# A change to a kernel

A Trainium2 kernel in Tile for eight cores. Each change is traced through the code before it is run; then its result is given, and at the end why.

## The inputs

From the reference program:

~~~python
D_MODEL = 2048
BATCH = 1
SEQ = 256
DEPTH = 1
MIX_WIDTH = D_MODEL
POOL_WIDTH = MIX_WIDTH // 2
RWKV_WIDTH = MIX_WIDTH - POOL_WIDTH
POOL_WINDOWS = (2, 4, 8, 16)
N_POOL_GROUPS = len(POOL_WINDOWS)
POOL_GROUP = POOL_WIDTH // N_POOL_GROUPS
HEAD_SIZE = 64
N_RWKV_HEADS = RWKV_WIDTH // HEAD_SIZE
D_DECAY_LORA = 64
D_AAA_LORA = 64
D_MV_LORA = 32
D_GATE_LORA = 160
D_FF = 4 * D_MODEL
D_PLE = 256
NORM_EPS = 1e-6
GN_EPS = 64e-5
SHIFT_WIDTH = 3 * RWKV_WIDTH + D_DECAY_LORA + D_AAA_LORA + D_GATE_LORA
IN_WIDTH = POOL_WIDTH + SHIFT_WIDTH
kernel_name = "hymba_pool_rwkv7_hybrid"
_drawn_inputs = setup_float32
def setup_float32(seed: int = 0) -> dict:
    key = jax.random.key(0)
    ks = iter(jax.random.split(key, 40))
    f32 = jnp.float32
    def nrm(shape, scale):
        return jax.random.normal(next(ks), shape, f32) * scale
    def unif(shape, lo, hi):
        return jax.random.uniform(next(ks), shape, f32, minval=lo, maxval=hi)
    L, Lm1, D, R = DEPTH, DEPTH - 1, D_MODEL, RWKV_WIDTH
    return {
        "x": nrm((BATCH, SEQ, D), 1.0),
        "p": nrm((DEPTH, BATCH, SEQ, D_PLE), 1.0),
        "attn_norm": 1.0 + nrm((L, D), 0.02),
        "w_in": nrm((L, D, IN_WIDTH), D ** -0.5),
        "mu_shift": unif((L, SHIFT_WIDTH), 0.0, 1.0),
        "w_vres_dn": nrm((Lm1, D, D_MV_LORA), D ** -0.5),
        "mu_vres": unif((Lm1, D_MV_LORA), 0.0, 1.0),
        "v0": nrm((Lm1, R), 0.5),
        "v_up": nrm((Lm1, D_MV_LORA, R), D_MV_LORA ** -0.5),
        "pool_w": nrm((L, N_POOL_GROUPS, POOL_GROUP, POOL_GROUP), POOL_GROUP ** -0.5),
        "pool_scale": 0.5 + nrm((L, POOL_WIDTH), 0.1),
        "w0": unif((L, R), -4.0, 1.0),
        "w_up": nrm((L, D_DECAY_LORA, R), D_DECAY_LORA ** -0.5),
        "a0": nrm((L, R), 0.3),
        "a_up": nrm((L, D_AAA_LORA, R), D_AAA_LORA ** -0.5),
        "g_up": nrm((L, D_GATE_LORA, R), D_GATE_LORA ** -0.5),
        "k_k": 0.85 + nrm((L, R), 0.05),
        "k_a": 1.0 + nrm((L, R), 0.05),
        "r_k": nrm((L, N_RWKV_HEADS, HEAD_SIZE), 0.1),
        "gn_g": 1.0 + nrm((L, R), 0.02),
        "gn_b": nrm((L, R), 0.02),
        "w_out": nrm((L, MIX_WIDTH, D), MIX_WIDTH ** -0.5),
        "mlp_norm": 1.0 + nrm((L, D), 0.02),
        "w_ffn_up": nrm((L, D, D_FF), D ** -0.5),
        "w_ffn_down": nrm((L, D_FF, D), D_FF ** -0.5),
        "ple_norm": 1.0 + nrm((L, D), 0.02),
        "w_ple_gate": nrm((L, D, D), D ** -0.5),
        "w_ple_proj": nrm((L, D_PLE, D), D_PLE ** -0.5),
        "final_norm": 1.0 + nrm((D,), 0.02),
    }
def setup_float32(seed=0):
    import zlib
    import numpy as np
    out = dict(_drawn_inputs(seed))
    spreads = {}
    factors = {'attn_norm': 3.654,
     'k_k': 47.686,
     'k_a': 2.773,
     'gn_g': 155.484,
     'gn_b': 165.842,
     'mlp_norm': 10.407,
     'ple_norm': 200.0,
     'final_norm': 20.332,
     'p': 8.0,
     'pool_scale': 6.216,
     'w_ple_gate': 8.0,
     'w_ple_proj': 8.0}
    for name, (base, spread) in spreads.items():
        noise = np.random.default_rng([zlib.crc32(name.encode()), seed]).standard_normal(out[name].shape)
        drawn = base * np.exp(spread * noise) if base else spread * noise
        out[name] = __import__('jax').numpy.asarray(drawn.astype(out[name].dtype))
    for name, factor in factors.items():
        out[name] = (out[name] * factor).astype(out[name].dtype)
    return out
def setup_inputs():
    return {k: jnp.asarray(v).astype(jnp.bfloat16) for k, v in setup_float32(0).items()}
~~~

## The kernel

This version passes the check below. Parts that the changes do not touch are left out, as marked.

~~~python
import math
import ml_dtypes
import numpy as np
import concourse.bass as bass
from concourse import mybir
ALL = ("core_a", "core_b", "hbm")
AF = mybir.ActivationFunctionType
OP = mybir.AluOpType
BF = mybir.dt.bfloat16
F32 = mybir.dt.float32
def input_shard_spec():
    spec = {
        "w_out": (None, None, ALL),
        "w_ffn_up": (None, None, ALL),
        "w_ffn_down": (None, ALL, None),
        "w_ple_gate": (None, None, ALL),
        "w_ple_proj": (None, None, ALL),
        "pool_w": (None, ("core_a", "core_b"), None, "hbm"),
        "r_k": (None, ALL, None),
        "final_norm": (ALL,),
    }
    for n in ("pool_scale", "w0", "a0", "k_k", "k_a", "gn_g", "gn_b", "mlp_norm", "ple_norm"):
# ... lines 23 to 42 left out
_MN = ["us", "ui", "u16", "l16", "u32", "l32", "l64", "i64"]
def _const_pack():
    ms = _masks()
    ident = np.eye(128, dtype=np.float32)
    bo = np.kron(np.eye(2), np.ones((64, 64))).astype(np.float32)
    p = np.arange(128)
    blk4 = (p[:, None] // 4 == p[None, :] // 4).astype(np.float32)
    tm = (p[:, None] == 4 * np.arange(32)[None, :]).astype(np.float32)
    hsel = np.kron(np.eye(2), np.ones((64, 1))).astype(np.float32)
    parts = [ident, blk4, tm, hsel, bo, np.ones((128, 128), np.float32)] + [ms[n] for n in _MN]
    return np.concatenate(parts, 1).astype(ml_dtypes.bfloat16)
def _pool_mats():
    out = np.zeros((4, 256, 256), np.float32)
    for gi, win in enumerate((2, 4, 8, 16)):
        for t in range(256):
            lo = max(0, t - win + 1)
            out[gi, lo:t + 1, t] += 1.0 / min(t + 1, win)
            out[gi, t, t] -= 1.0
    return out.astype(ml_dtypes.bfloat16)
def _lora_coefs():
    co = np.zeros((288, 4), np.float32)
    co[0:64] = (0, 0, 1, 1)
    co[64:128] = (1, 0, 0, 1)
    co[128:] = (0, 0, 0.5, 0.5)
    return co.reshape(8, 36, 4)
def kernel(tc, ins, outs):
    nc = tc.nc
    G8 = [list(range(8))]
    NCH, C = 4, 64
    with tc.sbuf_pool(name="sb", bufs=1) as sb, tc.psum_pool(name="pp", bufs=1) as pp:
        cnt = [0]
        def T(shape, dt=BF, name=None, tag=None):
            cnt[0] += 1
            if name is None and tuple(shape)[1:] == (256,) and dt == F32:
                return sb.tile(shape, dt, name=f"t{cnt[0]}", tag="tf", bufs=7)
            if name is None and tuple(shape) == (128, 4, 64) and dt == BF:
                return sb.tile(shape, dt, name=f"t{cnt[0]}", tag="m4", bufs=16)
            if name is None and tuple(shape) == (128, 4, 128) and dt == F32:
                return sb.tile(shape, dt, name=f"t{cnt[0]}", tag="rl", bufs=2)
            if tag is not None:
                return sb.tile(shape, dt, name=name, tag=tag, bufs=1)
            return sb.tile(shape, dt, name=name or f"t{cnt[0]}")
        def PS(dt=F32):
            cnt[0] += 1
            t = pp.tile([128, 512], F32, name=f"ps{cnt[0]}", tag="ps", bufs=7)
            return t[:] if dt == F32 else t[:].bitcast(BF)
        V, A, PE = nc.vector, nc.scalar, nc.tensor
# ... lines 90 to 104 left out
        with tc.collective(replica_groups=G8, shared_outs=[s[:] for s in shared], sems=26) as cc, tc.manual_schedule():
            semi = [0]
            def send(dst, src, pat="R p f -> S p R f", kind="repeat"):
                i = semi[0]
                semi[0] += 1
                inc = cc.remote_dma_broadcast_einops(dst, src, remote_sem=cc.sems[i], **{kind: pat})
                cc.wait_inc(cc.sems[i], inc, acquire=[dst])
            x = ins["x"]
            w_in = ins["w_in"]
            SY = nc.sync
            GP = nc.gpsimd
# ... lines 116 to 119 left out
            NC_ = _const_pack().shape[1]
# ... lines 121 to 123 left out
            warm = sb.tile([128, 512], BF, name="warm", tag="rl", bufs=2)
# ... lines 125 to 131 left out
            def addrow(eng, sv, name, ap, n=1, w=128):
                o = nrow.get(id(sv), 0)
                rows[name] = (sv, o)
                eng.dma_start(out=sv[o:o + n, 0:w], in_=ap)
                nrow[id(sv)] = o + n
            xown = T([128, 512], name="xown")
            def xload(eng, q):
                eng.dma_start(out=xs[:, q], in_=xv[:, :, q * 512:(q + 1) * 512])
# ... lines 140 to 156 left out
            def lwd(src, o, i, lo, hi):
                SY.dma_start(out=lw[o:o + hi - lo, i, :], in_=src[lo:hi, :])
            ws = {}
            def wsec(nm, base, hf):
                if nm not in ws:
                    ws[nm] = {"k": x2w[:, 0], "r": x2w[:, 1]}.get(nm) if nm != "v" else T([128, 16, 128], name="wv", tag="wv")
                src = w_in[0, hf * 1024:(hf + 1) * 1024, bass.ds(psy * 128 + base, 128)]
                SY.dma_start(out=ws[nm][:, hf * 8:(hf + 1) * 8, :], in_=src.rearrange("(k p) c -> p k c", p=128))
            wp = T([128, 16, 256], name="wp", tag="wp")
            def wpd(q):
                src = w_in[0, q * 512:(q + 1) * 512, bass.ds((psy // 2) * 256, 256)]
                SY.dma_start(out=wp[:, q * 4:(q + 1) * 4, :], in_=src.rearrange("(k p) c -> p k c", p=128))
            wo = T([128, 16, 256], name="wo", tag="wo2")
            def wod(q):
                SY.dma_start(out=wo[:, q * 4:q * 4 + 4, :], in_=ins["w_out"][0, q * 512:(q + 1) * 512, :].rearrange("(k p) c -> p k c", p=128))
# ... lines 172 to 186 left out
            def wvd(q):
                src = w_in[0, q * 512:(q + 1) * 512, bass.ds(psy * 128 + 3072, 128)]
                SY.dma_start(out=gate_v[:, q * 4:(q + 1) * 4, :], in_=src.rearrange("(k p) c -> p k c", p=128))
# ... lines 190 to 197 left out
            def mb(n, k=2):
                return mk[n].unsqueeze(1).to_broadcast([128, k, 64])
            wps = pp.tile([128, 512], F32, name="wps", tag="wps", bufs=1)
            zer = T([128, 128], name="zer")
            V.memset(zer[:], 0.0)
            def keepwarm(n, w=4):
                for _ in range(n):
                    PE.matmul(wps[:, 0:w * 128], lhsT=zer[:], rhs=zer[:].unsqueeze(1).to_broadcast([128, w, 128]), start=True, stop=True)
# ... lines 206 to 219 left out
            def rsq(out, ssq, scale, eps, n, k=1):
                m = T([n, k], F32)
                V.tensor_scalar(m[:], ssq, scale, eps, OP.mult, OP.add)
                GP.tensor_tensor(out, m[:], nhalf[0:n, 0:k], OP.pow)
# ... lines 224 to 228 left out
            def zl_mm(q):
                for kt in range(4 * q, 4 * q + 4):
                    PE.matmul(zl_p[0:36, 0:256], lhsT=wl[:, kt, :], rhs=xT[:, kt, :], start=kt == 0, stop=kt == 15)
            rown = T([128, 1], F32, name="rown")
            an = T([128, 16], F32, name="an")
            blkf = sb.tile([128, 128], F32, name="blkf", tag="rl", bufs=2)
            identf = T([128, 128], F32, name="identf")
            tps = {}
            def xtr(q):
                tps[q] = [PS(BF).rearrange("p (k t) -> p k t", k=4) for _ in range(2)]
                for k in range(4):
                    for a in range(2):
                        PE.transpose(tps[q][k // 2][:, k % 2, a * 128:(a + 1) * 128], xs[:, q, a, k * 128:(k + 1) * 128], ident)
            def xev(q):
                for k in range(4):
                    kt = q * 4 + k
                    if k < 2:
                        V.tensor_scalar(xT[:, kt, :], tps[q][0][:, k, :], an[:, kt:kt + 1], None, OP.mult)
                    else:
                        A.activation(xT[:, kt, :], tps[q][1][:, k % 2, :], AF.Copy, scale=an[:, kt:kt + 1])
# ... lines 249 to 268 left out
            def unpack(sv, name, act=False):
                sv_p = PS(BF)
                PE.transpose(sv_p[:, 0:32], sv[:], ident[0:32, 0:32])
                sc = T([128, 32], F32, name=name)
                if act:
                    A.activation(sc[:], sv_p[:, 0:32], AF.Copy)
                else:
                    V.tensor_copy(sc[:], sv_p[:, 0:32])
                scs[id(sv)] = sc
            def col(n, j=0, p=128):
                sv, o = rows[n]
                return scs[id(sv)][0:p, o + j:o + j + 1]
# ... lines 281 to 291 left out
            def zmm(wt, n, zp, kts=range(16)):
                for kt in kts:
                    PE.matmul(zp[0:n, 0:256], lhsT=wt[:, kt, :], rhs=xT[:, kt, :], start=kt == 0, stop=kt == 15)
            def shift(nm, zp, n, mucol, outs_, deng, rbv=None):
                zc = zcs[nm]
                if zp is not None:
                    V.tensor_tensor(zc[:, 1:257], zp[0:n, 0:256], rb[0:n, :] if rbv is None else rbv, OP.mult)
                df = T([n, 256], F32)
                deng.tensor_tensor(df[:], zc[:, 0:256], zc[:, 1:257], OP.subtract)
                for o in outs_:
                    V.scalar_tensor_tensor(o, df[:], mucol, zc[:, 1:257], OP.mult, OP.add)
# ... lines 303 to 348 left out
            wpos = [0]
            def wuload(n):
                for i in range(wpos[0], min(wpos[0] + n, 16)):
                    cb, q = i // 4, i % 4
                    if i == wpos[0]:
                        V.memset(wu[0:1, q * 4, cb * 256:cb * 256 + 1], 0.0)
                    SY.dma_start(out=wu[:, q * 4:q * 4 + 4, cb * 256:cb * 256 + 256],
                                 in_=ins["w_ffn_up"][0, q * 512:(q + 1) * 512, cb * 256:cb * 256 + 256].rearrange("(k p) c -> p k c", p=128))
                wpos[0] += n
            unpack(svB, "scB", True)
            hw0, ha0, hka, omka = (T([128, 1], F32) for _ in range(4))
            GP.tensor_scalar(hw0[:], col("w0"), 0.5, None, OP.mult)
            GP.tensor_scalar(ha0[:], col("a0"), 0.5, None, OP.mult)
            GP.tensor_scalar(hka[:], col("ka"), 0.5, None, OP.mult)
            GP.tensor_scalar(omka[:], col("ka"), -0.5, 1.0, OP.mult, OP.add)
            k_ = T([128, 256], F32, name="k_")
            shift("k", None, 128, col("muk"), [k_[:]], V)
            kks = T([128, 256], name="kks", tag="kks")
            A.activation(kks[:], k_[:], AF.Square, scale=col("kk"))
            kk0 = T([128, 256], F32)
            V.tensor_scalar(kk0[:], k_[:], col("kk"), None, OP.mult)
            r_p = PS()
            zmm(ws["r"], 128, r_p)
            zr = zcs["r"]
            def lora(pairs, p, o):
                for n, (i, r) in enumerate(pairs):
                    PE.matmul(p[:, o:o + 256], lhsT=lw[:, i, :], rhs=lall[:, r, :], start=n == 0, stop=n == len(pairs) - 1)
# ... lines 376 to 383 left out
            rnt = T([128, 4], F32, name="rnt")
            GP.tensor_tensor(rnt[:], knm[:], nhalf[:], OP.pow)
            H2 = [slice(0, 128), slice(128, 256)]
            HS = (slice(0, 64), slice(64, 128))
            e5 = -0.5 * math.exp(-0.5)
            def F128(dt=F32):
                cnt[0] += 1
                return sb.tile([128, 128], dt, name=f"f{cnt[0]}", tag="f128", bufs=8)
            def M2(n=2, name=None, dt=BF):
                cnt[0] += 1
                if name:
                    return sb.tile([128, n, 64], dt, name=name)
                return sb.tile([128, n, 64], dt, name=f"m{cnt[0]}", tag=f"m2_{n}", bufs=18 if n == 2 else 8)
            def c2(ap):
                return ap.rearrange("p (c s) -> p c s", c=2)
            def PS3(n):
                return PS()[:, 0:64 * n].rearrange("p (c s) -> p c s", c=n)
            def mm4(out, lhsT, rhs, extra=()):
                for c in range(2):
                    for h in HS:
                        prs = [(lhsT, rhs), *extra]
                        for n, (l, r) in enumerate(prs):
                            PE.matmul(out(c)[h], lhsT=l(c)[h], rhs=r(c)[h], start=n == 0, stop=n == len(prs) - 1)
            def ch(t):
                return lambda c: t[:, c, :]
            fillers = []
            vz = []
            def vmm(kt):
                if kt == 0:
                    vz.append(PS())
                PE.matmul(vz[0][:, 0:256], lhsT=gate_v[:, kt, :], rhs=xT[:, kt, :], start=kt == 0, stop=kt == 15)
            for kt in range(16):
                fillers.append(lambda kt=kt: vmm(kt))
            zdt = T([128, 2, 2, 256], name="zdt", tag="pj")
            zpt, dT = zdt[:, 0], zdt[:, 1]
            rstd = T([128, 2], F32, name="rstd")
            qz = [None, None]
            def qmm(a, kt):
                if kt == 0:
                    qz[a] = PS()
                PE.matmul(qz[a][:, 0:256], lhsT=xT[:, kt, a * 128:(a + 1) * 128], rhs=wp[:, kt, :], start=kt == 0, stop=kt == 15)
                if kt == 15:
                    A.activation(zpt[:, a, :], qz[a][:, 0:256], AF.Copy, scale=rstd[:, a:a + 1])
            for a in range(2):
                for q in range(4):
                    for kt in range(4 * q, 4 * q + 4):
                        fillers.append(lambda a=a, kt=kt: qmm(a, kt))
            nfill = [0]
            def fill(n):
                for _ in range(n):
                    if nfill[0] < len(fillers):
                        fillers[nfill[0]]()
                        nfill[0] += 1
            wk = T([128, 8, 256], F32, name="wk", tag="xs")
            L, Ep, En, Ea, ta, km, r_, v_ = (wk[:, i, :] for i in range(8))
            at, rt, bt, kt_ = ([M2(2, f"{n}{h}") for h in range(2)] for n in ("at", "rt", "bt", "kt"))
            rtf, ktf, MrkT = ([M2(2, f"{n}{h}", F32) for h in range(2)] for n in ("rtf", "ktf", "MrkT"))
# ... lines 441 to 443 left out
            F = T([128, 3], F32, name="F")
# ... lines 445 to 448 left out
            for h in range(2):
                A.activation(ta[:, H2[h]], ua_p[:, 128 * h:128 * h + 128], AF.Tanh, bias=ha0[:], scale=0.5)
            Lcs, lds = [F128(), F128()], [F128(), F128()]
            def ldecay(h):
                sl = H2[h]
                V.tensor_scalar(lds[h][:], tws[h][:], e5, e5, OP.mult, OP.add)
                V.tensor_tensor_scan(L[:, sl], rmask[:, sl], lds[h][:], 0.0, OP.mult, OP.add)
            def lcen(h):
                Lh = L3[:, 2 * h:2 * h + 2, :]
                V.scalar_tensor_tensor(c2(Lcs[h][:]), Lh[:, :, 63:64].to_broadcast([128, 2, 64]), -0.5, Lh, OP.mult, OP.add)
                A.activation(En[:, H2[h]], Lcs[h][:], AF.Exp, scale=-1.0)
            def lprev(h):
                La = F128()
                V.tensor_tensor(La[:], Lcs[h][:], lds[h][:], OP.subtract)
                A.activation(Ea[:, H2[h]], La[:], AF.Exp)
            def mab_mm(h):
                pA = PS3(4)
                pa_[h] = pA
                mm4(lambda c: pA[:, c, :], ch(at[h]), ch(bt[h]))
                mm4(lambda c: pA[:, 2 + c, :], ch(bt[h]), ch(at[h]))
            pas = [T([128, 4, 64], name=f"pas{h}") for h in range(2)]
            def mab_mask(h):
                pA = pa_[h]
                A1[h], A1T[h] = M2(), M2()
                V.tensor_tensor(A1[h][:], pA[:, 0:2, :], mb("l16"), OP.mult)
                V.tensor_tensor(A1T[h][:], pA[:, 2:4, :], mb("u16"), OP.mult)
            def mab_pas(h):
                A.activation(pas[h][:], pa_[h], AF.Copy)
            def mab_i(h):
                IM[h], IMT[h] = M2(), M2()
                GP.tensor_tensor(IM[h][:], A1[h][:], mb("i64"), OP.add)
                GP.tensor_tensor(IMT[h][:], A1T[h][:], mb("i64"), OP.add)
            i64 = lambda c: mk["i64"]
            def pair(lx, rx, lz, rz, ex=None, ez=None, nf=0, act=False):
                p = PS3(4)
                o = M2(4)
                mm4(ch(p[:, 0:2]), ch(lx), ch(rx), extra=[(i64, ch(ex))] if ex is not None else ())
                mm4(ch(p[:, 2:4]), ch(lz), ch(rz), extra=[(i64, ch(ez))] if ez is not None else ())
                if ex is not None or act:
                    A.activation(o[:], p, AF.Copy)
                else:
                    V.tensor_copy(o[:], p)
                fill(nf)
                return o[:, 0:2], o[:, 2:4]
            B2, B2T, B4, B4T, B8, B8T, P1, P1T, P2, P2T = ([None, None] for _ in range(10))
            def stB2(h, nf):
                B2[h], B2T[h] = pair(A1T[h], A1[h], A1[h], A1T[h], nf=nf, act=True)
            def stB4(h, nf):
                B4[h], B4T[h] = pair(B2T[h], B2[h], B2[h], B2T[h])
                P1[h], P1T[h] = pair(IMT[h], B2[h], IM[h], B2T[h], IM[h], IMT[h], nf=nf)
            def stB8(h, nf):
                B8[h], B8T[h] = pair(B4T[h], B4[h], B4[h], B4T[h])
                P2[h], P2T[h] = pair(P1T[h], B4[h], P1[h], B4T[h], P1[h], P1T[h], nf=nf)
            def stX(h, nf):
                X[h], Z[h] = pair(P2T[h], B8[h], P2[h], B8T[h], P2[h], P2T[h], nf=nf)
            qs, p2 = [F128(), F128()], [F128(), F128()]
            rnx = T([128, 4, 64], name="rnx")
            rnx2 = rnx[:].rearrange("p x j -> p (x j)")
            def lab_q(h):
                V.scalar_tensor_tensor(qs[h][:], ta[:, H2[h]], 1.0, kk0[:, H2[h]], OP.add, OP.mult)
            def lab_e(h):
                V.scalar_tensor_tensor(qs[h][:], qs[h][:], 0.5, En[:, H2[h]], OP.mult, OP.mult)
            def lab_p(h):
                GP.tensor_tensor(p2[h][:], kk0[:, H2[h]], Ea[:, H2[h]], OP.mult)
            def lab(h):
                V.tensor_tensor(bt[h][:], c2(qs[h][:]), c2(rn_p[:, H2[h]]), OP.mult)
                V.scalar_tensor_tensor(at[h][:], c2(p2[h][:]), -1.0, c2(rn_p[:, H2[h]]), OP.mult, OP.mult)
            rdf = T([128, 256], F32)
            junk = T([128, 128], name="junk")
            gbias = T([128, 1], F32, name="gbias")
            gs = T([128, 256], F32, name="gs")
            G1 = T([128, 256], F32, name="G1")
            def k_act(h):
                sl = H2[h]
                km1s[h] = F128()
                A.activation(km1s[h][:], ta[:, sl], AF.Identity, scale=hka[:], bias=omka[:])
            def k_pool(h):
                sl = H2[h]
                GP.tensor_tensor(km[:, sl], km1s[h][:], k_[:, sl], OP.mult)
                GP.tensor_tensor(ktf[h][:], c2(km[:, sl]), c2(En[:, sl]), OP.mult)
                GP.tensor_copy(kt_[h][:], ktf[h][:])
            def ep(h):
                A.activation(Ep[:, H2[h]], Lcs[h][:], AF.Exp)
            def o_masks(h):
                O32[h], O32T[h], O64[h] = M2(), M2(), M2()
                GP.tensor_tensor(O32[h][:], pas[h][:, 0:2, :], mb("l32"), OP.mult)
                GP.tensor_tensor(O32T[h][:], pas[h][:, 2:4, :], mb("u32"), OP.mult)
                GP.tensor_tensor(O64[h][:], pas[h][:, 0:2, :], mb("l64"), OP.mult)
            km1s = [None, None]
            T2, T1 = [None, None], [None, None]
            def stT(h, nf):
                T2[h], T1[h] = pair(O32T[h], X[h], O32[h], Z[h], nf=nf, act=True)
            def stX2(h, nf):
                X[h], Z[h] = pair(Z[h], T2[h], X[h], T1[h], X[h], Z[h], nf=nf)
            vbk = [T([128, 3, 2, 64], name=f"vbk{h}") for h in range(2)]
            vtf = [T([128, 2, 64], F32, name=f"vtf{h}") for h in range(2)]
            WA = [T([128, 2, 2, 64], name=f"WA{h}") for h in range(2)]
# ... lines 546 to 550 left out
            def mak_mm(h):
                pKs[h] = PS3(2)
                mm4(ch(pKs[h]), ch(kt_[h]), ch(at[h]))
            def mak(h):
                MakT[h] = M2()
                V.tensor_tensor(MakT[h][:], pKs[h], mb("us"), OP.mult)
            def tok(h):
                tk_p = PS(BF)[:, 0:384].rearrange("p (m c s) -> p m c s", m=3, c=2)
                for m, src in enumerate((bt[h], kt_[h], at[h])):
                    for c in range(2):
                        for hh in HS:
                            PE.transpose(tk_p[hh, m, c, :], src[hh, c, :], ident[hh, hh])
                A.activation(vbk[h][:, 0:2], tk_p[:, 0:2], AF.Copy)
                A.activation(WA[h][:, :, 1, :], tk_p[:, 2], AF.Copy)
            def tokv(h):
                vt_p = PS3(2)
                vh = c2(v_[:, H2[h]])
                for c in range(2):
                    for hh in HS:
                        PE.transpose(vt_p[hh, c, :], vh[hh, c, :], identf[hh, hh])
                A.activation(vbk[h][:, 2], vt_p, AF.Copy)
                A.activation(vtf[h][:], vt_p, AF.Copy)
            def stW(h):
                pW = PS3(2)
                mm4(ch(pW), ch(MakT[h]), Vt[h])
                A.activation(WA[h][:, :, 0, :], pW, AF.Copy)
            pRs = [None, None]
            def stR(h):
                pR = pRs[h] = PS3(4)
                mm4(lambda c: pR[:, c, :], ch(bt[h]), ch(rt[h]))
                mm4(lambda c: pR[:, 2 + c, :], ch(ktf[h]), ch(rtf[h]))
            def stRm(h):
                pR = pRs[h]
                MrbT[h] = M2()
                V.tensor_tensor(MrbT[h][:], pR[:, 0:2, :], mb("ui"), OP.mult)
                V.tensor_tensor(MrkT[h][:], pR[:, 2:4, :], mb("ui"), OP.mult)
            T64, Z64 = [None, None], [None, None]
            def stT64(h):
                pT1 = PS3(2)
                mm4(ch(pT1), ch(O64[h]), ch(Z[h]))
                T64[h] = M2()
                V.tensor_copy(T64[h][:], pT1)
            def stZ64(h):
                pZ = PS3(2)
                mm4(ch(pZ), ch(X[h]), ch(T64[h]), extra=[(i64, ch(Z[h]))])
                Z64[h] = M2()
                V.tensor_copy(Z64[h][:], pZ)
# ... lines 598 to 600 left out
            def brs(h):
                GP.tensor_tensor(br[:, H2[h]], r_[:, H2[h]], km[:, H2[h]], OP.mult)
                GP.tensor_tensor(vg[:, H2[h]], v_[:, H2[h]], gs[:, H2[h]], OP.mult)
            bos = [None, None]
            def bo(h):
                bos[h] = PS()
                PE.matmul(bos[h][:, 0:128], lhsT=brk[:], rhs=br[:, H2[h]], start=True, stop=True)
            def a2(h):
                V.tensor_tensor(A2[:, H2[h]], bos[h][:, 0:128], vg[:, H2[h]], OP.mult)
                V.tensor_tensor(A2[:, H2[h]], A2[:, H2[h]], gbg[:, H2[h]], OP.add)
            po = T([128, 256], name="po")
            def pool_d(h):
                d_p = PS()
                for m in range(2):
                    for a in range(h + 1):
                        PE.matmul(d_p[:, m * 128:(m + 1) * 128], lhsT=zpt[:, a, m * 128:(m + 1) * 128], rhs=pm[:, a, H2[h]], start=a == 0, stop=a == h)
                A.activation(dT[:, :, H2[h]], d_p[:, 0:256].rearrange("p (m t) -> p m t", m=2), AF.Copy)
            def pool_o(h):
                po_p = PS()
                for m in range(2):
                    PE.matmul(po_p[:, 0:128], lhsT=pw[:, m, :], rhs=dT[:, m, H2[h]], start=m == 0, stop=m == 1)
                A.activation(po[:, H2[h]], po_p[:, 0:128], AF.Copy, scale=col("psc"))
                send(poolall[:, :, H2[h]], po[:, H2[h]])
            Uv, Ua, PT, RT = ([None, None] for _ in range(4))
            def stU(h):
                pU = PS()[:, 0:256].rearrange("p (c x s) -> p c x s", c=2, x=2)
                mm4(lambda c: pU[:, c, :, :], ch(Z64[h]), lambda c: WA[h][:, c, :, :])
                Uv[h], Ua[h] = M2(), M2()
                V.tensor_copy(Ua[h][:], pU[:, :, 1, :])
                A.activation(Uv[h][:], pU[:, :, 0, :], AF.Copy)
            def stP(h):
                pP = PS3(4)
                mm4(lambda c: pP[:, c, :], ch(Ua[h]), Bt[h])
                mm4(lambda c: pP[:, 2 + c, :], ch(Ua[h]), ch(MrbT[h]))
                PT[h], RT[h] = M2(), M2()
                V.tensor_tensor(PT[h][:], pP[:, 0:2, :], mb("i64"), OP.add)
                V.tensor_tensor(RT[h][:], pP[:, 2:4, :], rtf[h][:], OP.add)
            mixs = [T([128, 128], name=f"mix{h}") for h in range(2)]
            mv = T([128, 4, 2], F32, name="mv")
# ... lines 640 to 642 left out
            def state(c):
                h, i = c // 2, c % 2
                S = Ss[-1]
                s_p = PS()
                for hh in HS:
                    prs = [(Bt[h](i), Uv[h][:, i, :]), (Kt[h](i), Vt[h](i))] + ([(PT[h][:, i, :], S[:])] if S is not None else [])
                    for n, (l, r) in enumerate(prs):
                        PE.matmul(s_p[hh, 0:64], lhsT=l[hh], rhs=r[hh], start=n == 0, stop=n == len(prs) - 1)
                Sn = T([128, 64], name=f"S{c}")
                A.activation(Sn[:], s_p[:, 0:64], AF.Copy, scale=F[:, c:c + 1])
                Ss.append(Sn)
            def outp(c):
                h, i = c // 2, c % 2
                S = Ss[c]
                y_p = PS()
                for hh in HS:
                    prs = [(MrkT[h][:, i, :], vtf[h][:, i, :]), (MrbT[h][:, i, :], Uv[h][:, i, :])] + ([(RT[h][:, i, :], S[:])] if S is not None else [])
                    for n, (l, r) in enumerate(prs):
                        PE.matmul(y_p[hh, 0:64], lhsT=l[hh], rhs=r[hh], start=n == 0, stop=n == len(prs) - 1)
                V.bn_stats(st[:, c, :], y_p[:, 0:64])
                V.bn_aggr(mv[:, c, :], st[:, c, :])
                ys.append(y_p)
# ... lines 665 to 667 left out
            def gn_rs(c, n):
                rsq(rs[:, c:c + n], mv[:, c:c + n, 1], 1.0, 64e-5, 128, n)
            def mix_y(c):
                V.tensor_scalar(yn[:, c, :], ys[c][:, 0:64], mv[:, c, 0:1], rs[:, c:c + 1], OP.subtract, OP.mult)
                if yts[c // 2] is None:
                    yts[c // 2] = PS()
                for hh in HS:
                    PE.transpose(yts[c // 2][hh, (c % 2) * 64:(c % 2) * 64 + 64], yn[hh, c, :], identf[hh, hh])
            def mixout(hf):
                my = F128()
                V.tensor_tensor(my[:], yts[hf][:, 0:128], G1[:, H2[hf]], OP.mult)
                V.tensor_tensor(mixs[hf][:], my[:], A2[:, H2[hf]], OP.add)
                send(rwall[hf][:], mixs[hf][:])
            x1 = T([128, 2, 256], F32, name="x1")
            sq1 = T([128, 2, 256], name="sq1")
            x1g = [T([128, 2, 128], name=f"x1g{h}") for h in range(2)]
            wos = [[None, None], [None, None]]
            def wo_a(hf):
                tsl = slice(hf * 128, hf * 128 + 128)
                for j in range(2):
                    wos[hf][j] = PS()
                    PE.matmul(wos[hf][j][:, 0:128], lhsT=xo[:, hf, j * 128:(j + 1) * 128], rhs=ident, start=True, stop=False)
                    for R in range(8):
                        PE.matmul(wos[hf][j][:, 0:128], lhsT=wo[:, R, j * 128:(j + 1) * 128], rhs=poolall[:, R, tsl], start=False, stop=False)
            def wo_b(hf):
                tsl = slice(hf * 128, hf * 128 + 128)
                for j in range(2):
                    o_p = wos[hf][j]
                    for R in range(8):
                        PE.matmul(o_p[:, 0:128], lhsT=wo[:, 8 + R, j * 128:(j + 1) * 128], rhs=rwall[hf][:, R, :], start=False, stop=R == 7)
                    A.activation(x1g[hf][:, j, :], o_p[:, 0:128], AF.Copy, scale=col("mn", j))
                    if hf == 0:
                        send(x1all[hf][:, :, j * 128:(j + 1) * 128], x1g[hf][:, j, :])
                if hf == 1:
                    send(x1all[hf], x1g[hf][:].rearrange("p j t -> p (j t)"))
                for j in range(2):
                    V.tensor_copy(x1[:, j, tsl], wos[hf][j][:, 0:128])
            def wo_sq(hf):
                tsl = slice(hf * 128, hf * 128 + 128)
                A.activation(sq1[:, :, tsl], x1[:, :, tsl], AF.Square)
            pT = T([128, 2, 256], name="pT")
            pj = T([128, 2, 256], F32, name="pj")
            def pt_mm():
                pT_p = PS(BF).rearrange("p (j t) -> p j t", j=4)
                for j in range(2):
                    for a in range(2):
                        PE.transpose(pT_p[:, j, a * 128:(a + 1) * 128], pt[:, a, j * 128:(j + 1) * 128], ident)
                A.activation(pT[:], pT_p[:, 0:2, :], AF.Copy)
            def pj_mm():
                for a in range(2):
                    pj_p = PS()
                    for j in range(2):
                        PE.matmul(pj_p[:, 0:256], lhsT=pT[:, j, a * 128:(a + 1) * 128], rhs=wj[:, j, :], start=j == 0, stop=j == 1)
                    A.activation(pj[:, a, :], pj_p[:, 0:256], AF.Copy, scale=0.5)
            wd = T([128, 8, 2048], name="wd")
            wg = T([128, 16, 256], name="wg", tag="wp")
            dpos = [0]
            def wdload(n):
                for cb in range(dpos[0], min(dpos[0] + n, 8)):
                    if cb == dpos[0]:
                        V.memset(wd[0:1, 0, cb * 256:cb * 256 + 1], 0.0)
                    SY.dma_start(out=wd[:, :, cb * 256:cb * 256 + 256],
                                 in_=ins["w_ffn_down"][0, :, cb * 256:cb * 256 + 256].rearrange("(k p) c -> p k c", p=128))
                dpos[0] += n
            def wgload():
                for hf in range(4):
                    SY.dma_start(out=wg[:, hf * 4:hf * 4 + 4, :], in_=ins["w_ple_gate"][0, hf * 512:(hf + 1) * 512, :].rearrange("(k p) c -> p k c", p=128))
            def ssq1_a():
                s1_p = PS()
                for j in range(2):
                    PE.matmul(s1_p[0:1, 0:256], lhsT=ones[:, 0:1], rhs=sq1[:, j, :], start=j == 0, stop=j == 1)
                s1 = T([1, 256], F32)
                A.activation(s1[:], s1_p[0:1, 0:256], AF.Copy)
                send(sq1all[:], s1[:], "R p f -> S (R p) f")
            r2b = T([128, 256], F32, name="r2b")
            def ssq1_b():
                s1b_p = PS()
                PE.matmul(s1b_p[:, 0:256], lhsT=onesf[0:8, :], rhs=sq1all[:], start=True, stop=True)
                V.tensor_scalar(r2b[:], s1b_p[:, 0:256], 1.0 / 2048, 1e-6, OP.mult, OP.add)
                V.reciprocal(r2b[:], r2b[:])
            ldecay(0)
            lcen(0)
            V.tensor_copy(rnx[:], rnt[:].unsqueeze(2).to_broadcast([128, 4, 64]))
            lprev(0)
            lab_q(0)
            V.tensor_scalar(lds[1][:], tws[1][:], e5, e5, OP.mult, OP.add)
            lab_e(0)
            V.tensor_tensor(p2[0][:], kk0[:, H2[0]], Ea[:, H2[0]], OP.mult)
            k_act(0)
            ep(0)
            k_act(1)
            k_pool(0)
            GP.tensor_tensor(qs[1][:], ta[:, H2[1]], kk0[:, H2[1]], OP.mult)
            GP.tensor_tensor(qs[1][:], qs[1][:], kk0[:, H2[1]], OP.add)
            fill(4)
            g_p = PS()
            lora([(5, 3), (6, 4), (7, 5), (8, 6), (9, 7)], g_p, 0)
            for i in range(5, 10):
                PE.matmul(g_p[:, 256:257], lhsT=lw[:, i, :], rhs=halfs[0:36, :], start=i == 5, stop=i == 9)
            rn_p = PS()
            for a in range(2):
                PE.matmul(rn_p[:, a * 128:(a + 1) * 128], lhsT=rnx2[:, a * 128:(a + 1) * 128], rhs=ident, start=True, stop=True)
            fill(8)
            lab(0)
            V.tensor_tensor_scan(L[:, H2[1]], rmask[:, H2[1]], lds[1][:], 0.0, OP.mult, OP.add)
            mab_mm(0)
            fill(4)
            mab_mask(0)
            mab_pas(0)
            mab_i(0)
            V.tensor_tensor(zr[:, 1:257], r_p[:, 0:256], rb[:], OP.mult)
            lcen(1)
            stB2(0, 3)
            for a in range(2):
                V.scalar_tensor_tensor(junk[:], identf[:], 1.0, rb[:, a * 128:(a + 1) * 128], OP.mult, OP.mult, accum_out=rstd[:, a:a + 1])
            V.tensor_tensor(zcs["v"][:, 1:257], vz[0][:, 0:256], rb[:], OP.mult)
            stB4(0, 3)
            V.tensor_tensor(rdf[:], zr[:, 0:256], zr[:, 1:257], OP.subtract)
            o_masks(0)
            stB8(0, 0)
            shift("v", None, 128, col("muv"), [v_], V)
            mak_mm(0)
            fill(3)
            V.scalar_tensor_tensor(r_, rdf[:], col("mur"), zr[:, 1:257], OP.mult, OP.add)
            stX(0, 3)
            V.tensor_tensor(rtf[0][:], c2(r_[:, H2[0]]), c2(Ep[:, H2[0]]), OP.mult)
            GP.tensor_copy(rt[0][:], rtf[0][:])
            mak(0)
            lprev(1)
            lab_p(1)
            lab_e(1)
            stT(0, 0)
            tok(0)
            tokv(0)
            wuload(9)
            k_pool(1)
            stX2(0, 0)
            lab(1)
            stW(0)
            stR(0)
            stT64(0)
            stRm(0)
            fill(3)
            unpack(svC, "scC", True)
            ep(1)
            A.activation(gbias[:], g_p[:, 256:257], AF.Copy)
            A.activation(gs[:], g_p[:, 0:256], AF.Identity, bias=gbias[:])
            GP.tensor_scalar(brk[:], bones, col("rk"), None, OP.mult)
            brs(0)
            stZ64(0)
            V.tensor_tensor(Fs[:].unsqueeze(2), L3[:, 0:3, 63:64], L3[:, 1:4, 63:64], OP.add)
            A.activation(F[:], Fs[:], AF.Exp, scale=0.5)
            fill(4)
            stU(0)
            pool_d(0)
            fill(2)
            stP(0)
            mab_mm(1)
            state(0)
            mab_mask(1)
            mab_pas(1)
            mab_i(1)
            bo(0)
            outp(0)
            gn_rs(0, 1)
            fill(1)
            outp(1)
            pool_o(0)
            A.activation(G1[:], gs[:], AF.Copy, scale=col("gg"))
            A.activation(gbg[:], gs[:], AF.Copy, scale=col("gb"))
            gn_rs(1, 1)
            stB2(1, 0)
            state(1)
            a2(0)
            o_masks(1)
            fill(8)
            mix_y(0)
            mix_y(1)
            mixout(0)
            stB4(1, 0)
            wuload(2)
            V.tensor_tensor(rtf[1][:], c2(r_[:, H2[1]]), c2(Ep[:, H2[1]]), OP.mult)
            GP.tensor_copy(rt[1][:], rtf[1][:])
            brs(1)
            mak_mm(1)
            wo_a(0)
            stB8(1, 0)
            mak(1)
            tok(1)
            tokv(1)
            stX(1, 0)
            fill(2)
            wo_b(0)
            stR(1)
            stRm(1)
            stW(1)
            stT(1, 0)
            wuload(5)
            fill(100)
            bo(1)
            a2(1)
            stX2(1, 0)
            pool_d(1)
            pt_mm()
            stT64(1)
            wo_sq(0)
            pj_mm()
            pool_o(1)
            stZ64(1)
            dsw = T([128, 2, 2, 8, 128], name="dsw", tag="wo2")
            dsend = [[dsw[:, h, j] for j in range(2)] for h in range(2)]
            hTw = T([128, 2, 8, 128], name="hTw", tag="wv")
            hfs = [hTw[:, h] for h in range(2)]
            u_ps = {}
            def upg(hf, f4, f, g):
                if f == 0 and g == 0:
                    u_ps[hf, f4] = PS().rearrange("p (f t) -> p f t", f=4)
                u_p = u_ps[hf, f4]
                ft = f4 * 4 + f
                for n in range(4 * g, 4 * g + 4):
                    kt = 2 * (n % 8) + n // 8
                    PE.matmul(u_p[:, f, :], lhsT=wu[:, kt, ft * 128:(ft + 1) * 128],
                              rhs=x1all[hf][:, kt // 2, (kt % 2) * 128:(kt % 2) * 128 + 128], start=n == 0, stop=n == 15)
                if f == 3 and g == 3:
                    rl = T([128, 4, 128], F32)
                    A.activation(rl[:], u_p, AF.Relu)
                    V.tensor_tensor(hfs[hf][:, f4 * 4:f4 * 4 + 4, :], rl[:], rl[:], OP.mult)
            groups = [(hf, f4, f, g) for hf in range(2) for f4 in range(2) for f in range(4) for g in range(4)]
            gpos = [0]
            def ff(n):
                for k in groups[gpos[0]:gpos[0] + n]:
                    upg(*k)
                gpos[0] += n
            keepwarm(1, 2)
            ff(1)
            stU(1)
            ff(2)
            stP(1)
            ff(2)
            state(2)
            outp(2)
            gn_rs(2, 1)
            wdload(1)
            ff(2)
            outp(3)
            gn_rs(3, 1)
            ff(6)
            mix_y(2)
            mix_y(3)
            ff(2)
            mixout(1)
            wdload(1)
            tw = T([128, 8, 256], F32, name="tw", tag="xs")
            x1h, x1l = (tw[:, i, :].bitcast(BF).rearrange("p (j t) -> p j t", j=2) for i in range(2))
            x2 = tw[:, 2:4, :]
            def x1hl():
                GP.tensor_copy(x1h, x1[:])
                GP.tensor_tensor(x1l, x1[:], x1h, OP.subtract)
            wo_a(1)
            ff(5)
            wo_b(1)
            wo_sq(1)
            wdload(6)
            wgload()
            x1hl()
            ff(4)
            ssq1_a()
            ff(100)
            ssq1_b()
            def down(hf, j, d0, n):
                hT = hfs[hf]
                dn_p = PS().rearrange("p (f t) -> p f t", f=4)
                for dd in range(n):
                    mt = (d0 + dd) * 2 + j
                    for ft in range(8):
                        PE.matmul(dn_p[:, dd, :], lhsT=wd[:, ft, mt * 128:(mt + 1) * 128], rhs=hT[:, ft, :], start=ft == 0, stop=ft == 7)
                V.tensor_tensor(dsend[hf][j][:, d0:d0 + n, :], dn_p[:, 0:n, :],
                                r2b[:, hf * 128:hf * 128 + 128].unsqueeze(1).to_broadcast([128, n, 128]), OP.mult)
            def a2a(hf, j):
                send(dall[hf][j], dsend[hf][j], "R p S f -> S p R f", "rearrange")
            sq2 = tw[:, 6, :].bitcast(BF).rearrange("p (h j t) -> p h j t", h=2, j=2)
            def x2copy(hf, j):
                tsl = slice(hf * 128, hf * 128 + 128)
                V.tensor_copy(x2[:, j, tsl], rps[hf, j][:, 0:128])
# ... lines 952 to 968 left out
            def s2mm(hf):
                tsl = slice(hf * 128, hf * 128 + 128)
                s2_p = PS()
                for j in range(2):
                    PE.matmul(s2_p[:, 0:1], lhsT=sq2[:, hf, j, :], rhs=ones[:, 0:1], start=j == 0, stop=j == 1)
                s2 = T([128, 1], F32)
                A.activation(s2[:], s2_p[:, 0:1], AF.Copy)
                send(sq2all[hf][:], s2[:])
            def xtmm(hf):
                tsl = slice(hf * 128, hf * 128 + 128)
                xt_p = PS()
                for j in range(2):
                    PE.matmul(xt_p[:, j * 128:(j + 1) * 128], lhsT=x2[:, j, tsl], rhs=identf[:], is_transpose=True, start=True, stop=True)
                V.tensor_tensor(pjx[:, hf, :], xt_p[:, 0:256], pj[:, hf, :], OP.add)
            hr2 = [None, None]
            gts = [None, None]
            def gate_r(hf):
                s2s = T([128, 1], F32)
                V.tensor_reduce(s2s[:], sq2all[hf][:].rearrange("p r f -> p (r f)"), mybir.AxisListType.X, OP.add)
                hr2[hf] = T([128, 1], F32, name=f"hr2{hf}")
                rsq(hr2[hf][:], s2s[:], 4.0 / 2048, 4e-6, 128)
            def gate_mm(hf, j, rs=range(8)):
                if gts[hf] is None:
                    gts[hf] = PS()
                for R in rs:
                    PE.matmul(gts[hf][:, 0:256], lhsT=x2all[hf][j][:, R, :], rhs=wg[:, 2 * R + j, :], start=j == 0 and R == 0, stop=j == 1 and R == 7)
            tgs = [None, None]
            def gate_t(hf):
                tgs[hf] = T([128, 256], F32)
                A.activation(tgs[hf][:], gts[hf][:, 0:256], AF.Tanh, scale=hr2[hf][:])
            fins = [T([128, 256], name=f"fin{hf}") for hf in range(2)]
            s3ps = [T([128, 1], F32, name=f"s3p{hf}") for hf in range(2)]
            def final_x(hf):
                x3 = T([128, 256], F32)
                fin = fins[hf]
                jk = T([128, 256])
                for fn in (lambda o: V.tensor_tensor(x3[:, o], tgs[hf][:, o], pj[:, hf, o], OP.mult),
                           lambda o: V.tensor_tensor(x3[:, o], x3[:, o], pjx[:, hf, o], OP.add),
                           lambda o: V.tensor_tensor(fin[:, o], x3[:, o], fnb[:, o], OP.mult)):
                    for q in range(2):
                        fn(slice(q * 128, q * 128 + 128))
                A.activation(jk[:], x3[:], AF.Square, accum_out=s3ps[hf][:])
            def final_s(hf):
                if hf == 0:
                    send(s3all[0][:], s3ps[0][:])
                    send(finall[0][:], fins[0][:])
                else:
                    send(finall[1][:, :, 0:128], fins[1][:, 0:128])
                    send(s3all[1][:], s3ps[1][:])
                    send(finall[1][:, :, 128:256], fins[1][:, 128:256])
            obw = T([128, 2, 8, 256], name="obw", tag="wo2")
            r3s = [T([128, 1], F32, name=f"r3{h}") for h in range(2)]
            def final_r(hf):
                s3 = T([128, 1], F32)
                V.tensor_reduce(s3[:], s3all[hf][:].rearrange("p r f -> p (r f)"), mybir.AxisListType.X, OP.add)
                rsq(r3s[hf][:], s3[:], 1.0 / 2048, 1e-6, 128)
            def final_o(hf):
                ob = obw[:, hf]
                for lo, hi, eng in ((0, 3, nc.sync), (6, 8, nc.scalar), (3, 6, nc.sync)):
                    if lo == 6:
                        A.activation(ob[:, lo:hi], finall[hf][:, lo:hi, :], AF.Copy, scale=r3s[hf][:])
                    else:
                        V.tensor_scalar(ob[:, lo:hi], finall[hf][:, lo:hi, :], r3s[hf][:], None, OP.mult)
                    eng.dma_start(out=outs[0][0, hf * 128:(hf + 1) * 128, lo * 256:hi * 256], in_=ob[:, lo:hi].rearrange("p r f -> p (r f)"))
# ... lines 1033 to 1072 left out
~~~

## The check

Each version is built for the chip and then run in the instruction-level simulator with its race detector on. The run must end, and the outputs must be finite and agree with the reference within bounds. A version can fail by a data race, a semaphore race, a deadlock, NaN or inf, wrong values, a read of memory that it has not written, or a refusal by the build. The simulator fills memory that was never written with NaN and refuses most reads of bytes that still belong to an earlier tile. Tile gives a tile its slot at its first write; tiles of one tag take their slots in the order in which the code first writes them, while other ready work may be reordered; a deadlock over slots is found when the kernel is built.

## Change 1, to the kernel above

~~~diff
--- before.py
+++ after.py
@@ -393,7 +393,7 @@
                 cnt[0] += 1
                 if name:
                     return sb.tile([128, n, 64], dt, name=name)
-                return sb.tile([128, n, 64], dt, name=f"m{cnt[0]}", tag=f"m2_{n}", bufs=18 if n == 2 else 8)
+                return sb.tile([128, n, 64], dt, name=f"m{cnt[0]}", tag=f"m2_{n}", bufs=16 if n == 2 else 8)
             def c2(ap):
                 return ap.rearrange("p (c s) -> p c s", c=2)
             def PS3(n):
@@ -414,7 +414,7 @@
                 PE.matmul(vz[0][:, 0:256], lhsT=gate_v[:, kt, :], rhs=xT[:, kt, :], start=kt == 0, stop=kt == 15)
             for kt in range(16):
                 fillers.append(lambda kt=kt: vmm(kt))
-            zdt = T([128, 2, 2, 256], name="zdt", tag="pj")
+            zdt = T([128, 2, 2, 256], name="zdt")
             zpt, dT = zdt[:, 0], zdt[:, 1]
             rstd = T([128, 2], F32, name="rstd")
             qz = [None, None]
@@ -514,7 +514,8 @@
                 V.tensor_tensor(bt[h][:], c2(qs[h][:]), c2(rn_p[:, H2[h]]), OP.mult)
                 V.scalar_tensor_tensor(at[h][:], c2(p2[h][:]), -1.0, c2(rn_p[:, H2[h]]), OP.mult, OP.mult)
             rdf = T([128, 256], F32)
-            junk = T([128, 128], name="junk")
+            sq1 = T([128, 2, 256], name="sq1")
+            junk = sq1[:, 0, 0:128]
             gbias = T([128, 1], F32, name="gbias")
             gs = T([128, 256], F32, name="gs")
             G1 = T([128, 256], F32, name="G1")
@@ -607,6 +608,7 @@
                 PE.matmul(bos[h][:, 0:128], lhsT=brk[:], rhs=br[:, H2[h]], start=True, stop=True)
             def a2(h):
                 V.tensor_tensor(A2[:, H2[h]], bos[h][:, 0:128], vg[:, H2[h]], OP.mult)
+            def a2b(h):
                 V.tensor_tensor(A2[:, H2[h]], A2[:, H2[h]], gbg[:, H2[h]], OP.add)
             po = T([128, 256], name="po")
             def pool_d(h):
@@ -679,7 +681,6 @@
                 V.tensor_tensor(mixs[hf][:], my[:], A2[:, H2[hf]], OP.add)
                 send(rwall[hf][:], mixs[hf][:])
             x1 = T([128, 2, 256], F32, name="x1")
-            sq1 = T([128, 2, 256], name="sq1")
             x1g = [T([128, 2, 128], name=f"x1g{h}") for h in range(2)]
             wos = [[None, None], [None, None]]
             def wo_a(hf):
@@ -757,8 +758,6 @@
             ep(0)
             k_act(1)
             k_pool(0)
-            GP.tensor_tensor(qs[1][:], ta[:, H2[1]], kk0[:, H2[1]], OP.mult)
-            GP.tensor_tensor(qs[1][:], qs[1][:], kk0[:, H2[1]], OP.add)
             fill(4)
             g_p = PS()
             lora([(5, 3), (6, 4), (7, 5), (8, 6), (9, 7)], g_p, 0)
@@ -775,11 +774,13 @@
             mab_mask(0)
             mab_pas(0)
             mab_i(0)
+            GP.tensor_tensor(qs[1][:], ta[:, H2[1]], kk0[:, H2[1]], OP.mult)
+            GP.tensor_tensor(qs[1][:], qs[1][:], kk0[:, H2[1]], OP.add)
             V.tensor_tensor(zr[:, 1:257], r_p[:, 0:256], rb[:], OP.mult)
             lcen(1)
             stB2(0, 3)
             for a in range(2):
-                V.scalar_tensor_tensor(junk[:], identf[:], 1.0, rb[:, a * 128:(a + 1) * 128], OP.mult, OP.mult, accum_out=rstd[:, a:a + 1])
+                V.scalar_tensor_tensor(junk, identf[:], 1.0, rb[:, a * 128:(a + 1) * 128], OP.mult, OP.mult, accum_out=rstd[:, a:a + 1])
             V.tensor_tensor(zcs["v"][:, 1:257], vz[0][:, 0:256], rb[:], OP.mult)
             stB4(0, 3)
             V.tensor_tensor(rdf[:], zr[:, 0:256], zr[:, 1:257], OP.subtract)
@@ -793,19 +794,20 @@
             V.tensor_tensor(rtf[0][:], c2(r_[:, H2[0]]), c2(Ep[:, H2[0]]), OP.mult)
             GP.tensor_copy(rt[0][:], rtf[0][:])
             mak(0)
-            lprev(1)
-            lab_p(1)
-            lab_e(1)
             stT(0, 0)
             tok(0)
             tokv(0)
+            fill(1)
             wuload(9)
+            stX2(0, 0)
+            lprev(1)
+            lab_p(1)
             k_pool(1)
-            stX2(0, 0)
-            lab(1)
+            lab_e(1)
             stW(0)
             stR(0)
             stT64(0)
+            lab(1)
             stRm(0)
             fill(3)
             unpack(svC, "scC", True)
@@ -817,9 +819,8 @@
             stZ64(0)
             V.tensor_tensor(Fs[:].unsqueeze(2), L3[:, 0:3, 63:64], L3[:, 1:4, 63:64], OP.add)
             A.activation(F[:], Fs[:], AF.Exp, scale=0.5)
-            fill(4)
+            fill(3)
             stU(0)
-            pool_d(0)
             fill(2)
             stP(0)
             mab_mm(1)
@@ -828,21 +829,24 @@
             mab_pas(1)
             mab_i(1)
             bo(0)
+            pool_d(0)
             outp(0)
             gn_rs(0, 1)
+            a2(0)
+            outp(1)
             fill(1)
-            outp(1)
             pool_o(0)
             A.activation(G1[:], gs[:], AF.Copy, scale=col("gg"))
             A.activation(gbg[:], gs[:], AF.Copy, scale=col("gb"))
             gn_rs(1, 1)
             stB2(1, 0)
             state(1)
-            a2(0)
+            pt_mm()
             o_masks(1)
-            fill(8)
+            fill(6)
             mix_y(0)
             mix_y(1)
+            a2b(0)
             mixout(0)
             stB4(1, 0)
             wuload(2)
@@ -850,30 +854,27 @@
             GP.tensor_copy(rt[1][:], rtf[1][:])
             brs(1)
             mak_mm(1)
+            pj_mm()
             wo_a(0)
             stB8(1, 0)
             mak(1)
             tok(1)
+            wo_b(0)
             tokv(1)
             stX(1, 0)
-            fill(2)
-            wo_b(0)
+            wuload(5)
+            fill(3)
             stR(1)
             stRm(1)
             stW(1)
             stT(1, 0)
-            wuload(5)
-            fill(100)
+            fill(3)
             bo(1)
             a2(1)
-            stX2(1, 0)
+            a2b(1)
+            stX2(1, 100)
             pool_d(1)
-            pt_mm()
-            stT64(1)
-            wo_sq(0)
-            pj_mm()
-            pool_o(1)
-            stZ64(1)
+            keepwarm(1, 2)
             dsw = T([128, 2, 2, 8, 128], name="dsw", tag="wo2")
             dsend = [[dsw[:, h, j] for j in range(2)] for h in range(2)]
             hTw = T([128, 2, 8, 128], name="hTw", tag="wv")
@@ -898,8 +899,12 @@
                 for k in groups[gpos[0]:gpos[0] + n]:
                     upg(*k)
                 gpos[0] += n
-            keepwarm(1, 2)
-            ff(1)
+            stT64(1)
+            wo_sq(0)
+            ff(2)
+            pool_o(1)
+            stZ64(1)
+            ff(2)
             stU(1)
             ff(2)
             stP(1)
@@ -911,10 +916,10 @@
             ff(2)
             outp(3)
             gn_rs(3, 1)
-            ff(6)
+            ff(5)
             mix_y(2)
             mix_y(3)
-            ff(2)
+            ff(3)
             mixout(1)
             wdload(1)
             tw = T([128, 8, 256], F32, name="tw", tag="xs")
@@ -924,13 +929,13 @@
                 GP.tensor_copy(x1h, x1[:])
                 GP.tensor_tensor(x1l, x1[:], x1h, OP.subtract)
             wo_a(1)
-            ff(5)
+            ff(4)
             wo_b(1)
             wo_sq(1)
             wdload(6)
             wgload()
             x1hl()
-            ff(4)
+            ff(6)
             ssq1_a()
             ff(100)
             ssq1_b()
~~~

### Trace

1. The diff, hunk by hunk.
- `M2`: tag `m2_2` goes from 18 to 16 slots of 256 bytes.
- `zdt` loses `tag="pj"` and becomes a tile of its own, 2048 bytes.
- `junk` becomes `sq1[:, 0, 0:128]`, with `sq1` created earlier and its later creation removed.
- `a2` splits into `a2` (bonus times gate) and `a2b` (plus `gbg`).
- The two GP ops that write `qs[1]` move behind `mab_i(0)`.
- `lprev(1)`, `lab_p(1)`, `lab_e(1)` and `lab(1)` move later, `fill(1)` is added and `stX2(0,0)` moves up.
- `pool_d(0)` moves behind `bo(0)`, and the fill counts change.
- `a2(0)`, `outp(1)`, `pt_mm`, `a2b(0)`, `pj_mm` and `wo_b(0)` move in the middle part (tag `ps`, 7 banks).
- `wuload(5)` moves, `stX2(1,100)` takes the remaining fillers, and `stT64(1)`, `wo_sq(0)`, `pool_o(1)` and `stZ64(1)` move behind the definition of `ff`.
- The `ff` counts are redistributed.

2. Do 16 slots of `m2_2` suffice? The unnamed two-wide tiles of one half are A1, A1T, IM, IMT, O32, O32T, O64, MakT, MrbT, T64, Z64, Uv, Ua, PT, RT, 15 in all. For half 0, 4 are live after `mab_i(0)`, 2 after `stB2`, 0 after `stB4`, 3 after `o_masks(0)`, 4 after `mak(0)` and 2 after `stT`. `stW` and `stT64` leave 1 and `stRm(0)` makes it 2. `stZ64` peaks at 3, `stU` at 4, and `stP` at 5 before Ua dies. That leaves MrbT, Uv, PT and RT. `mab_mask(1)` and `mab_i(1)` bring 8. `stB2(1,0)` drops the A1 pair to 6, `state(1)` ends PT[0], and `outp(1)` has already ended MrbT and RT. The peak is 8 of 16. Tile 17 (A1T[1]) takes the place of A1[0], which died at `stB2(0,3)`. No cycle forms here.

3. Tag `m2_4`, 8 slots. Half 0 writes B2, B4, P1, B8, P2, X, T and X2, exactly 8. Tile 9 is written by `stB2(1,0)`, long after `stB2(0)`'s output was last read by `stB8(0)`'s predecessor `stB4(0)`. The last reader of X[0] and Z[0] is `stZ64(0)`, also earlier. This count is unaffected.

4. `zdt` against `pj`. With one slot, an earlier `pj_mm` would have had to wait for `pool_d(1)` and `pool_o(1)`, which now come after it; that would be a cycle. The new line `zdt = T([128, 2, 2, 256], name="zdt")` takes no shared tag, so `pj` gets its slot freely. The cost is at most 2048 bytes, less 512 from `m2_2` and 256 from `junk`: +1280 bytes. The total cannot be formed from the printed lines.

5. `junk`. Two `V.scalar_tensor_tensor` write bf16 [128,128] into `sq1[:, 0, 0:128]`; nobody reads those values. The next writer of these bytes is `wo_sq(0)` on the Scalar engine, on the same tile, so the overlap is tracked as write after write. `wo_sq` fills `[:, :, 0:128]` and then `[:, :, 128:256]` before `ssq1_a` reads all of it. The accumulator still goes to `rstd[:, a:a+1]`, read only from filler 32 on.

6. Fill counts, of 48 fillers (16 `vmm`, 16 `qmm(0)`, 16 `qmm(1)`). New sums: 4, 12, 16 before `mab_mask(0)`; then 19, 22, 25, 28; `fill(1)` 29; `fill(3)` 32; `fill(3)` 35; `fill(2)` 37; `fill(1)` 38; `fill(6)` 44; `fill(3)` 47; `fill(3)` 48. `vz[0]` is read after 16, so it is complete. Is `zpt[:, 0]` ready for `pool_d(0)`? `qmm(0,15)` is filler 32, run before `unpack(svC,...)`, and `pool_d(0)` uses `range(h + 1)` = only a=0. `pool_d(1)` needs filler 48, reached before `bo(1)`.

7. PSUM, 7 banks in `ps`, live tiles in program order.
- Opening: r_p, vz, g_p, rn_p = 4, with pA = 5. After `mab_pas(0)` and the `zr` line 3 remain. `stB2(0,3)` makes a temporary and then opens qz0, 4. The vz read leaves 3.
- `mak_mm(0)` makes 4 and `stX` 5. `mak(0)` leaves g_p, rn_p, qz0. `stR(0)` makes 4, `stT64` 5. `lab(1)` now ends rn_p later, but still before `stRm(0)`. Filler 32 ends qz0 and the `gs` line ends g_p.
- Middle: qz1, pA[1], a temporary for `state(0)` = 3. Then qz1, bos[0], d_p = 3; qz1, bos[0], ys[0] = 3; after `a2(0)` and `outp(1)`, 3. With yts[0] 3, since `mix_y(0)` reads ys[0] for the last time before it writes yts[0]. After `mixout(0)` 1.
- `mak_mm(1)` 2, `pj_mm` 3 or 4, `wo_a(0)` 4, `stB8` 5, after `wo_b(0)` only qz1.
- Tail: one u_p, ys[3], yts[1] = 3; later u_p, two wos and nothing else = 3, or 4 if a next u_p overlaps.
The peak is 5, below 7.

8. The `qs[1]` chain. GP writes `ta*kk0`, then adds `kk0`. `lab_e(1)` multiplies by 0.5 and `En[:, H2[1]]`, which `lcen(1)` wrote earlier. `lab(1)` reads `qs[1]` after `lab_e(1)` and `p2[1]` after `lab_p(1)`, whose `Ea` half comes from `lprev(1)`. `kk0` lives longer, but no [n,256] fp32 tile is created between the old and new places. In `f128` (8 slots), the printed tiles live at `lab_p(1)` are Lcs[1], qs[1], p2[1], km1s[1]: four, with room for La. The first consumer of `bt[1]` and `at[1]` is `mab_mm(1)`, later. `stR(0)` between them reads only half 0.

9. The `a2` split. Is `gbg` read before its write? `a2(0)` reads only `bos[0]` and `vg` (written by `brs(0)`). `a2b(0)` follows `A.activation(gbg[:], ...)`, and `mixout(0)` follows `a2b(0)`. For half 1, `a2(1)` and `a2b(1)` are adjacent and precede `mixout(1)`. The one PSUM operand per Vector op holds.

10. `pt_mm` and `pj_mm` earlier. They need `pt` and `wj`, whose loads are in lines left out. The main sequence from `ldecay(0)` to the old call is fully printed and loads neither, so both loads come before it. `pT` is written by `pt_mm` before `pj_mm` reads it. Readers of `pj` come much later.

11. Collectives. The sends keep their order: `pool_o(0)`, `mixout(0)`, two in `wo_b(0)`, `pool_o(1)`, `mixout(1)`, one in `wo_b(1)`, `ssq1_a`. So each keeps its semaphore index and all cores agree. Can a remote write now land on bytes still being read? A peer sends x1all[0] after this core's `mixout(0)`. Reads moved past it are fillers 45 and 46 of xT and wp; fillers 47 and 48 already read both tiles past that point. `poolall` half 1 is read first by `wo_a(1)`, after `pool_o(1)`. `wo_b(0)` waits only for `rwall[0]`, sent earlier by every core.

12. `ff` counts. 2, 4, 6, 8, then 10, 15, 18, 22, 28, all. The first 32 groups use hf 0, so x1all[1] is first read in `ff(100)`, after `wo_b(1)`. `wuload` gives 9+2+5 = 16 blocks before `ff`. Is `upg` defined before use? The moved `ff(2)` follows its definition. `outp(3)` finds Ss[3] from `state(2)`. `dsw` (tag `wo2`) is first written in `down`, after `wo_b(1)`.

13. Weighing. No printed line gives a read before its write, a slot cycle or a changed semaphore pairing. The riskiest new access is `pj_mm` writing `pj` before `pool_d(1)`; the untagged `zdt` closes it. What remains open is about 1.3 KB more SBUF against an unseen total. The forecast is a pass.

Verdict before the run: it passes the check (chance of passing: 82 in 100).

### Result

The version passed the check.

## Why change 1 passed

A near version deadlocked:

~~~text
concourse.bass_interp.DeadlockException: Deadlock detected!
Tile pj_476 (needed by I-995, InstActivation from kernel.py::722) is waiting for a slot of tag 'pj' (without tag= or offset=, a tile's tag is its name) of pool 'sb' (bufs=1); all of that tag's slots are held by zdt_412.
Tile ps245_1091 (needed by I-1092, InstMatmult from kernel.py::570) is waiting for a slot of tag 'ps' of pool 'pp' (bufs=7); all of that tag's slots are held by ps199_808, ps235_992, ps236_996, ps237_1000, ps238_1010, ps241_1031, ps244_1052.
If the tiles on a line above must be live at the same time, raise bufs= for their tag or give some of them another tag.
[cut]
~~~

From that version to this one:

~~~diff
--- before.py
+++ after.py
@@ -394,5 +394,5 @@
                 if name:
                     return sb.tile([128, n, 64], dt, name=name)
-                return sb.tile([128, n, 64], dt, name=f"m{cnt[0]}", tag=f"m2_{n}", bufs=18 if n == 2 else 8)
+                return sb.tile([128, n, 64], dt, name=f"m{cnt[0]}", tag=f"m2_{n}", bufs=16 if n == 2 else 8)
             def c2(ap):
                 return ap.rearrange("p (c s) -> p c s", c=2)
@@ -415,5 +415,5 @@
             for kt in range(16):
                 fillers.append(lambda kt=kt: vmm(kt))
-            zdt = T([128, 2, 2, 256], name="zdt", tag="pj")
+            zdt = T([128, 2, 2, 256], name="zdt")
             zpt, dT = zdt[:, 0], zdt[:, 1]
             rstd = T([128, 2], F32, name="rstd")
@@ -515,5 +515,6 @@
                 V.scalar_tensor_tensor(at[h][:], c2(p2[h][:]), -1.0, c2(rn_p[:, H2[h]]), OP.mult, OP.mult)
             rdf = T([128, 256], F32)
-            junk = T([128, 128], name="junk")
+            sq1 = T([128, 2, 256], name="sq1")
+            junk = sq1[:, 0, 0:128]
             gbias = T([128, 1], F32, name="gbias")
             gs = T([128, 256], F32, name="gs")
@@ -681,5 +682,4 @@
                 send(rwall[hf][:], mixs[hf][:])
             x1 = T([128, 2, 256], F32, name="x1")
-            sq1 = T([128, 2, 256], name="sq1")
             x1g = [T([128, 2, 128], name=f"x1g{h}") for h in range(2)]
             wos = [[None, None], [None, None]]
@@ -781,5 +781,5 @@
             stB2(0, 3)
             for a in range(2):
-                V.scalar_tensor_tensor(junk[:], identf[:], 1.0, rb[:, a * 128:(a + 1) * 128], OP.mult, OP.mult, accum_out=rstd[:, a:a + 1])
+                V.scalar_tensor_tensor(junk, identf[:], 1.0, rb[:, a * 128:(a + 1) * 128], OP.mult, OP.mult, accum_out=rstd[:, a:a + 1])
             V.tensor_tensor(zcs["v"][:, 1:257], vz[0][:, 0:256], rb[:], OP.mult)
             stB4(0, 3)
~~~

The change could most easily have broken at `pj_mm()`, which now stands ahead of `wo_a(0)`. Its `A.activation(pj[:, a, :], ...)` gives `pj` its slot at that first write. In the near version `zdt` carried `tag="pj"` with bufs=1, so the slot could be free only after the last reader of `zdt`. Those readers, `pool_d(1)` and `pool_o(1)`, stand later in the code, while the Scalar and Tensor work they need stands behind the blocked activation. The message says it: `pj_476` needed by I-995 waits while "all of that tag's slots are held by zdt_412".

The second line, `ps245_1091` against seven held banks, is likely a consequence: I-995 is also the evacuation of a `pj_p` bank, and later evacuations on the same queue are stuck behind it.

Here `zdt = T([128, 2, 2, 256], name="zdt")` has a tag of its own, so `pj` waits for nobody. The 2048 bytes this adds are partly met by `bufs=16` (512 bytes less) and by `junk` lying in `sq1` (256 less). The kernel built, so the sum fits. That the one slot is still held by `zdt_412` comes from the message. The kernel before the change kept the shared tag safely because `pj_mm()` stood behind `pool_d(1)`, with `pool_o(1)` needing nothing from `pj`.

On a chip. No chip run of this version is shown, and a pass in the simulator leaves that open.

The trace in hindsight. Step 4 decided it: it names the `pj` slot shared with `zdt` and the untagged line that frees it. The byte sum holds: 2048 - 512 - 256 = 1280.

Step 1 is false where it says that `stX2(1,100)` takes the remaining fillers. The counts of step 6 use up all 48 before `bo(1)`, so its fill of 100 finds none left.

Step 2 is right in its 15 tiles, in tile 17 and in its peak of 8, but false where `stB2(1,0)` drops the count "to 6". `outp(1)` stands before `stB2(1,0)` and has ended MrbT and RT, so the count goes from 6 to 4.

Step 3 stands: B2, B4, P1, B8, P2, X, T, X2 are 8.

Step 8 is false where it puts `stR(0)` between `lab(1)` and `mab_mm(1)`: `stR(0)` stands before `lab(1)`. That it reads only half 0 is true, so nothing turns on this.

The total in step 4 and the loads in step 10 rested on left-out lines; the pass settles both for the simulator.

To carry over. When a tile's first write is moved earlier under `tc.manual_schedule()`, check every tile that shares its tag: if the slot's last reader now depends on work behind the moved write on its engine, one slot deadlocks; a separate tag or a higher `bufs=`, paid for in bytes, cures it, and so does leaving the write in its old place.
